# A change to a kernel

A Trainium2 kernel in raw Bass. Each change is traced through the code before it is run; then its result is given, and at the end why.

## The inputs

From the reference program:

~~~python
D_MODEL = 1024
BATCH = 1
SEQ = 512
DEPTH = 2
CTX_LEN = 256
GRID_W = 64
EPS = 1e-6
A_WIDTH = D_MODEL // 4
A_HEADS = 4
A_HEAD_DIM = A_WIDTH // A_HEADS
CHUNK = 128
B_WIDTH = D_MODEL // 2
B_HEADS = 4
B_V_DIM = B_WIDTH // B_HEADS
B_QK_DIM = B_V_DIM // 2
ROPE_AXIS_DIM = B_QK_DIM // 2
ROPE_THETA = 10000.0
Q_BLOCK = 128
C_WIDTH = D_MODEL // 4
C_CONV = 31
MIX_WIDTH = A_WIDTH + B_WIDTH + C_WIDTH
QK_COLS = B_HEADS * 2 * B_QK_DIM
COL_A = 0
COL_Q = COL_A + 2 * A_WIDTH
COL_K = COL_Q + QK_COLS
COL_V = COL_K + QK_COLS
COL_C = COL_V + B_WIDTH
IN_COLS = COL_C + 2 * C_WIDTH
D_FF = ((8 * D_MODEL // 3 + 127) // 128) * 128
FFN_CONV = 3
F32 = jnp.float32
HEAD_DIM = 64
A_HEADS_2 = 8
A_KV_HEADS = 2
A_GROUP = A_HEADS_2 // A_KV_HEADS
B_HEADS_2 = 8
NA_ROWS = 8
NA_COLS = 16
MLA_HEADS = 16
MLA_Q_LORA = 768
MLA_KV_LORA = 256
MLA_NOPE_DIM = 64
MLA_ROPE_DIM = 32
MLA_V_DIM = 64
D_FF_2 = 2816
CONV_WIDTH = 3
N_MOD = 6
DEEPNORM_ALPHA = (2 * DEPTH) ** 0.25
def setup_inputs(seed=0):
    out = dict(first_inputs(seed))
    for name, value in second_inputs(seed + 1).items():
        if name != "x":
            out[name + "_2"] = value
    return out
def setup_inputs(seed=0):
    import zlib
    import numpy as np
    out = dict(_drawn_inputs(seed))
    spreads = {}
    factors = {'ln_v_g': 3.447,
     'ln_v_b': 7.989,
     'b_s': 7.976,
     'q_norm_g': 6.572,
     'k_norm_g': 6.123,
     'subln_g': 2.703,
     'conv_b': 8.0,
     'ln_c_g': 4.355,
     'ln_c_b': 8.0,
     'ffn_conv_b': 5.193,
     'ctx_2': 8.0,
     'c_ctx_2': 4.069,
     'l0_q_gain_2': 8.0,
     'l0_k_gain_2': 8.0,
     'l0_rpb_2': 6.536,
     'l0_ln1_b_2': 2.817,
     'l0_conv_b_2': 8.0,
     'l0_ln2_b_2': 2.819,
     'l1_cq_gain_2': 8.0,
     'l1_ckv_gain_2': 8.0,
     'l1_w_uq_2': 5.805,
     'l1_ln1_b_2': 2.945,
     'l1_conv_b_2': 36.073,
     'l1_ln2_b_2': 2.876}
    for name, (base, spread) in spreads.items():
        noise = np.random.default_rng([zlib.crc32(name.encode()), seed]).standard_normal(out[name].shape)
        drawn = base * np.exp(spread * noise) if base else spread * noise
        out[name] = __import__('jax').numpy.asarray(drawn.astype(out[name].dtype))
    for name, factor in factors.items():
        out[name] = (out[name] * factor).astype(out[name].dtype)
    return out
~~~

## The kernel

This version passes the check below. Parts that the changes do not touch are left out, as marked.

~~~python
import math
from contextlib import ExitStack, contextmanager
import numpy as np
import concourse.bass as bass
from concourse import mybir
ALU = mybir.AluOpType
ACT = mybir.ActivationFunctionType
AX = mybir.AxisListType
F32 = mybir.dt.float32
F32R = mybir.dt.float32r
P = 128
D = 1024
DC = D // P
LAT, CTX = 512, 256
TOK = LAT + CTX
NTC = TOK // P
GRID_W = 64
EPS = 1e-6
FFC = 22
HFF = FFC // 2
# ... lines 21 to 43 left out
    row, col = (pos // GRID_W).astype(np.float32), (pos % GRID_W).astype(np.float32)
# ... lines 45 to 64 left out
        self.t0 = None
# ... lines 66 to 68 left out
def build(nc, d, out):
# ... lines 70 to 72 left out
        x.t0 = sum(y.n for y in lin)
        lin.append(x)
        return x
    layers = []
    for blk in range(2):
# ... lines 78 to 126 left out
    with ctx:
# ... lines 128 to 138 left out
        X = place("X", [P, DC, TOK])
        hh0 = at[0]
        HH = place("HH", [P, DC, TOK], F32R)
        HL = place("HL", [P, DC, TOK], F32R)
        big0 = at[0]
        BIG = place("BIG", [P, 22 * TOK])
        big = lambda c: BIG[:, c * TOK:(c + 1) * TOK]
# ... lines 146 to 158 left out
        TMP = [place(f"TMP{i}", [P, TOK]) for i in range(3)]
        CST = place("CST", [P, CONST_COLS])
        PCOL = place("PCOL", [P, 2, P])
        MODS = [place(f"MOD{i}", [P, 2, 48]) for i in range(2)]
        MUL = place("MUL", [P, 2, 2, DC])
# ... lines 164 to 166 left out
        LAM = SM[:, 0:8]
# ... lines 168 to 203 left out
        HLF = place("HLF", [P, DC, TOK], F32, hh0 + DC * TOK * 4)
# ... lines 205 to 219 left out
        PS = [bank(f"PS{i}") for i in range(4)]
        LIN = PS[0:2]
        STAT, AUX = PS[2], PS[3]
        biasd = nc.dram_tensor("bias_rows", (64, 120 * 32), F32, kind="Internal").ap()
        def sem(name):
            return ctx.enter_context(nc.semaphore(name))
        class S:
# ... lines 227 to 229 left out
            tile_free = sem("tile_free")
# ... lines 231 to 238 left out
            act_step = sem("act_step")
            dve_step = sem("dve_step")
# ... lines 241 to 264 left out
            mean_in = sem("mean_in")
            mean_done = sem("mean_done")
            centered = sem("centered")
# ... lines 268 to 270 left out
            alpha_done = sem("alpha_done")
            gains_ready = sem("gains_ready")
# ... lines 273 to 280 stand in the diff
            qk_ready = sem("qk_ready")
            mix_in = sem("mix_in")
            mix_hi = sem("mix_hi")
            mix_ready = sem("mix_ready")
# ... lines 285 to 315 left out
            squares = sem("squares")
# ... lines 317 to 350 left out
            def seen(self, sem, n=1, lag=0):
                self.taken[sem] = self.taken.get(sem, 0) + n
                return max(self.taken[sem] - lag, 0)
            def one(self, sem, at=None):
                if at is None:
                    self.made[sem] = self.made.get(sem, 0) + 1
                    at = self.made[sem]
                self.last = (sem, at)
                return 1
        PARAMS = {}
        for li, L in enumerate(layers):
# ... lines 362 to 388 left out
        def par(li, n, c=0, parts=slice(0, P)):
# ... lines 390 to 402 left out
        for half in range(2):
# ... lines 404 to 434 left out
        def norm_chunks(name):
            return {"G": (2, 3), "C": (16, 17)}.get(name) or (qk_chunk(name),)
        def norm_toks(name, T):
            return TOK if name[0] == "K" else T
        def par_bank(n):
# ... lines 440 to 445 stand in the diff
        MOD_ACC = AUX[:, 0:256]
        def mod_columns(n0, n1):
            return AUX[:, 256 + n0:256 + n1]
        lead_next = {x.t0 + x.n: y.lead for x, y in zip(lin, lin[1:])}
        def tiles(x, body):
            for j in range(x.n):
                body(j, x.t0 + j, j % 2)
        def up_place(up, j, s):
            return AUX if up.lead and j == 2 else LIN[s % 2]
# ... lines 455 to 478 left out
        def attention_groups(L):
            blk, l = L["blk"], L["l"]
# ... lines 481 to 510 left out
        before = dict(steps=0, rounds=0, act=0, dve=0, halves=0, pool=0, weighed=0)
# ... lines 512 to 628 left out
        for L in layers:
# ... lines 630 to 715 left out
                sp.wait_ge(S.tile_done, L["w_out"].t0 + 1)
# ... lines 717 to 730 left out
        def _(pool):
# ... lines 732 to 776 left out
            def fill_bias():
# ... lines 778 to 784 left out
                for row in range(64):
                    u, c = row // 16, query_cols(row // 16)[row % 16]
                    start = min(max(c - 8, 0), 48)
                    split = 16 - start % 16
                    block = start // 16 - u if u < 3 else start // 48
                    for b, a, n, k in ((block, 16 - split, split, 0), (block + 1, 0, 16 - split, split)):
# ... lines 791 to 799 stand in the diff
                    pool.wait_ge(S.rope_free, w.seen(S.rope_free))
                    load_rows(2 * li + 1)
# ... lines 802 to 807 left out
                    if blk == 1 and l == 0:
                        up = layers[li - 1]["ffn"][1][0]
                        pool.wait_ge(S.tile_done, up.t0 + up.n)
                        stage_tokens(d["ctx_2"][0], CTX // P, LAT // P)
# ... lines 812 to 817 stand in the diff
                    for n, dst in enumerate((COS0, SIN0)):
                        pool.dma_start(dst[:], d["ropes"][blk, n]).then_inc(S.rope_landed, 16)
# ... lines 820 to 824 left out
                elif l == 0:
                    for n, dst in enumerate((COS, SIN)):
# ... lines 827 to 841 stand in the diff
            return e, AUX[:, 896:896 + k], SM[:, 16 + 12 * (n % 2):16 + 12 * (n % 2) + k]
        def many(grp):
            return len(grp) >= 6
        @block.tensor
        def _(pe):
# ... lines 847 to 857 left out
            def tile(t, kc, toks, hi, lo, out=None, mid=None, chunk=None, spare=False):
                slot = t % 2
                pe.wait_ge(S.hi_ready, t + 1)
                if t >= 2 and not spare:
                    pe.wait_ge(S.tile_free, t if out is not None else t - 1)
# ... lines 863 to 903 left out
            def linear(x, hi, lo, also=None, ready=None, order=range(DC), mid=None, chunk=None, spare=False, between=None):
                def body(j, t, s):
                    if j < x.lead:
                        if j == 0:
                            lead(x, hi, lo, ready, order, between)
                    else:
                        tile(t, x.kc, x.toks[j], hi, lo, None, mid and (lambda: mid(j)), None if j else chunk, spare and j == 2)
                    if also:
                        also(j)
                tiles(x, body)
# ... lines 914 to 997 left out
            def rs_read():
                if w.taken.get(S.rs_free, 0):
                    pe.wait_ge(S.rs_free, w.taken[S.rs_free])
                if w.taken.get(S.inverse_ready, 0):
                    pe.wait_ge(S.inverse_ready, w.taken[S.inverse_ready])
            def norm_parts(toks, center, chunk, full=True, summed=False):
                def statistics(n, grp):
# ... lines 1005 to 1014 left out
                    if many(grp):
                        pe.wait_ge(S.sq_added, w.seen(S.sq_added, 1 if summed else len(grp) - 1))
                        squares = [TMP[2]]
                    else:
                        first = w.taken.get(S.sq_ready, 0)
                        pe.wait_ge(S.sq_ready, w.seen(S.sq_ready, len(grp)))
                        squares = [TMP[(first + k) % 2] for k in range(len(grp))]
# ... lines 1022 to 1038 left out
            def norm(groups, toks, center, chunk, full=True, summed=False):
                rs_read()
                statistics, broadcast = norm_parts(toks, center, chunk, full, summed)
                n0 = w.made.get(S.rs_done, 0)
# ... lines 1043 to 1047 left out
            def token_sums(T, o, part, first, last_part):
                for a, m in spans(T):
                    last = mm(o[:, a:a + m], ONES[:, 0:1].to_broadcast([P, P]), part[:, a:a + m], first, last_part)
                return last
            def rms_sums(T):
                rs_read()
# ... lines 1054 to 1072 stand in the diff
                for b in batches:
                    if before := w.seen(S.turn_free, 1, 2):
                        pe.wait_ge(S.turn_free, before)
                    ps = (STAT, AUX)[turns[0] % 2]
# ... lines 1077 to 1080 left out
            def turns_read():
                if positive(w.taken.get(S.turn_free, 0)):
                    pe.wait_ge(S.turn_free, w.taken.get(S.turn_free, 0))
# ... lines 1084 to 1217 left out
            for li, L in enumerate(layers):
                blk, l, T = L["blk"], L["l"], L["T"]
# ... lines 1220 to 1258 left out
                if blk == 0:
                    def also(j):
                        if j == 2:
                            pe.wait_ge(S.lam_exp, li + 1)
                        if li == 0:
                            first_modulation(j)
                        for job in END.get(j, ()):
                            mixer_job(li, L, job)
# ... lines 1267 to 1287 left out
                if blk == 0:
# ... lines 1289 to 1297 left out
                    def head_norm(n):
# ... lines 1299 to 1302 left out
                elif l == 0:
                    pe.wait_ge(S.tile_free, L["w_in"].t0 + 18)
# ... lines 1305 to 1307 left out
                else:
# ... lines 1309 to 1317 left out
                    linear(L["w_in"], HH, HL, None, S.h_ready, mid=latent_jobs)
                    q0, k0, v0 = L["heads"][0]
                    pe.wait_ge(S.cq_ready, w.seen(S.cq_ready, 2))
                    linear(k0, CKH, CKL)
                    query_sums(n0 + 1, range(6))
                    linear(v0, CKH, CKL)
                    query_spread(n0 + 1)
                    w.seen(S.mix_hi, 4 * 2 + 2)
                    linear(L["q_rope"], CQH, CQL, None, S.cq_ready, range(6))
# ... lines 1327 to 1341 stand in the diff
                            if j in (3, 5):
                                turn_rows(2 * li + 3 + (j - 3) // 2)
                            if j == 6 and li == 0:
                                lam_sums(lam_bank(1))
                    linear(dn, MH, ML, next_layer, chunk=pair_ready)
                if li < 3:
# ... lines 1348 to 1354 stand in the diff
                for j in range(LAT // P):
                    last = pe.transpose(OUT_BANKS[j][:, c * P:(c + 1) * P], X[:, c, j * P:(j + 1) * P], IDENT)
# ... lines 1357 to 1359 left out
        def _(act):
# ... lines 1361 to 1363 left out
            EPSB = LAM[:, 7:8]
# ... lines 1365 to 1367 left out
            def split(t, s, kc):
# ... lines 1369 to 1372 left out
                act.activation(SPH[slot][:, 0:kc, :], RAW[slot][:, 0:kc, :], ACT.Copy).then_inc(S.hi_ready, 1)
# ... lines 1374 to 1380 left out
            def linear(x, evac, early=None, ahead=False):
                def body(j, t, s):
                    if x.lead and j < 2:
                        split_next(t + 1)
                    elif t + 1 < n_tiles and not (x.lead and j == 2):
                        split_next(t)
                    if early:
                        early(j)
                    if ahead:
                        split_next(t + 1)
                    evac(j, t, x.t0 + s)
                    if j == x.n - 1 and lead_next.get(t + 1) and not ahead:
                        split_next(t + 1)
                tiles(x, body)
            def squares_with(x, T, also=None):
                def evac(j, t, s):
                    if also:
                        also(j, t, s)
                    act.wait_ge(S.tile_free, t + 1)
                    act.wait_ge(*w.last)
                    act.activation(TMP[(s - x.t0) % 2][:, 0:T], X[:, j, 0:T], ACT.Square)\
                        .then_inc(S.sq_part, w.one(S.sq_part))
# ... lines 1403 to 1417 left out
            def norm(groups, toks, chunk, dim, center=False, full=True, summed=False, ahead=None):
                def root():
                    column_root(toks, dim, full)
                for grp in groups:
# ... lines 1422 to 1426 left out
                    if many(grp):
                        for k, c in enumerate(grp):
                            if center:
                                act.wait_ge(S.centered, w.seen(S.centered))
                            if k > 2:
                                act.wait_ge(S.sq_added, w.taken.get(S.sq_added, 0) + k - 2)
                            act.wait_ge(*w.last)
                            act.activation(TMP[k % 2 if k else 2][:, 0:toks], chunk(c)[:, 0:toks], ACT.Square)\
# ... lines 1435 to 1441 left out
                    for c in grp:
                        if center:
                            act.wait_ge(S.centered, w.seen(S.centered))
# ... lines 1445 to 1465 stand in the diff
                    if c >= 2:
                        act.wait_ge(S.h_ready, lows + c - 1)
                    for n, (a, m) in enumerate(spans(T)):
                        act.wait_ge(*w.last)
                        act.activation(TMP[c % 2][:, a:a + m], X[:, c, a:a + m], ACT.Identity, scale=MUL[:, k, n, c:c + 1],
                                       bias=MODS[li % 2][:, n, 24 * k + c:24 * k + c + 1]).then_inc(S.act_step, w.one(S.act_step))
                    act.wait_ge(*w.last)
                    act.activation(HH[:, c, 0:T], TMP[c % 2][:, 0:T], ACT.Copy).then_inc(S.h_hi, w.one(S.h_hi))
            def residual_scale(c, T):
                act.wait_ge(*w.last)
                act.activation(X[:, c, 0:T], X[:, c, 0:T], ACT.Identity, scale=N2[:, c:c + 1], bias=N2[:, 8 + c:9 + c])\
# ... lines 1477 to 1501 left out
            def attention(A, L):
# ... lines 1503 to 1524 left out
                def exps(n, e):
# ... lines 1526 to 1529 left out
                    for b in range(len(blocks)):
                        ex, ps, top, total = A.probs(n, e, b), A.scores(n, e, b), top_col(n, e, b), sum_col(n, e, b)
# ... lines 1532 to 1582 left out
            for li, L in enumerate(layers):
                blk, l, T = L["blk"], L["l"], L["T"]
# ... lines 1585 to 1718 left out
                elif l == 0:
                    def evac(j, t, s):
                        c = L["order"][j]
                        act.wait_ge(S.tile_done, t + 1)
                        act.wait_ge(*w.last)
                        if c < 6:
                            act.activation(big(c), LIN[s % 2][:, 0:TOK], ACT.Copy).then_inc(S.tile_free, w.one(S.tile_free, t + 1))
                        else:
                            dst = VRAW[:, c - 14, :] if c >= 14 else big(c)
                            for cols, src in by_columns(LIN[s % 2][:, 0:TOK], c):
                                last = act.activation(shaped(dst[:, cols], src), src, ACT.Copy, scale=0.125 if 10 <= c < 14 else 1.0)
                            last.then_inc(S.tile_free, w.one(S.tile_free, t + 1))
                        i = j + 1 - QK_AT
                        if 0 <= i < 5:
                            if i >= 2:
                                act.wait_ge(S.norm_used, norms_end + i - 1)
                            act.wait_ge(*w.last)
                            act.activation(TMP[i % 2][:, :], big(QK_CHUNKS[i]), ACT.Square).then_inc(S.squares, 1)
# ... lines 1737 to 1748 left out
                else:
                    def evac(j, t, s):
                        if j < DC:
                            act.wait_ge(S.gains_ready, 2)
                            residual_scale(j, T)
                        act.wait_ge(S.tile_done, t + 1)
                        toks = L["w_in"].toks[j]
                        if j < 2:
                            act.wait_ge(*w.last)
                            act.activation(RCK[:, j, :], LIN[s % 2][:, 0:TOK], ACT.Copy)\
                                .then_inc(S.tile_free, w.one(S.tile_free, t + 1))
                        elif j == 2:
                            act.wait_ge(*w.last)
                            act.activation(KR[:, :], LIN[s % 2][:, 0:TOK], ACT.Copy)\
                                .then_inc(S.tile_free, w.one(S.tile_free, t + 1))
                        else:
                            k = j - 3
                            if k > 2:
                                act.wait_ge(S.sq_added, added + k - 2)
                            act.wait_ge(*w.last)
                            act.activation(TMP[k % 2 if k else 2][:, 0:LAT], LIN[s % 2][:, 0:LAT], ACT.Square)\
                                .then_inc(S.sq_part, w.one(S.sq_part))
                            act.wait_ge(*w.last)
                            act.activation(RCQ[:, k, :], LIN[s % 2][:, 0:LAT], ACT.Copy)\
                                .then_inc(S.tile_free, w.one(S.tile_free, t + 1))
                        if j == 1:
                            for c in range(2):
                                square_single(RCK[:, c, :], TOK)
                        if j == 4:
                            for c in range(2):
                                act.wait_ge(S.mix_in, w.seen(S.mix_in))
                                act.wait_ge(*w.last)
                                act.activation(CKH[:, c, :], RCK[:, c, :], ACT.Copy).then_inc(S.mix_hi, w.one(S.mix_hi))
# ... lines 1782 to 1787 left out
                    def to(dst, toks, scale=1.0):
                        def evac(j, t, s):
                            act.wait_ge(S.tile_done, t + 1)
                            src = LIN[t % 2][:, 0:toks]
                            if dst is None:
                                act.activation(VV, src.rearrange("p (a n) -> p a n", a=3), ACT.Copy).then_inc(S.tile_free, 1)
                            else:
                                act.activation(dst[j][:, :], src, ACT.Copy, scale=scale).then_inc(S.tile_free, 1)
# ... lines 1796 to 1803 left out
                    for c in range(6):
                        act.wait_ge(S.mix_in, w.seen(S.mix_in))
                        act.wait_ge(*w.last)
                        act.activation(CQH[:, c, :], RCQ[:, c, :], ACT.Copy).then_inc(S.mix_hi, w.one(S.mix_hi))
                    linear(L["q_rope"], to(QR, LAT, MLA_SCALE))
                    linear(q0, to(QN[0:1], LAT, MLA_SCALE))
                    attention(L["attention"], L)
                if li == 2:
                    for c in range(DC):
                        act.wait_ge(*w.last)
                        act.activation(X[:, c, 0:T], X[:, c, 0:T], ACT.Copy, scale=DEEPNORM_ALPHA)\
                            .then_inc(S.alpha_done, w.one(S.alpha_done))
# ... lines 1816 to 1829 stand in the diff
                for half in range(2):
                    up, dn = L["ffn"][half]
                    def silu_or_hi(j, t, s):
                        f = j // 2
                        if j % 2 == 0:
# ... lines 1835 to 1837 left out
                            act.activation(TMP[0][:, 0:T], up_place(up, j, s)[:, 0:T], ACT.Identity, scale=par(li, "fw", FFC + fc), bias=par(li, "fb", fc))\
# ... lines 1839 to 1851 left out
                        if blk == 1 and half == 0 and 4 <= j < 4 + DC:
                            act.wait_ge(S.gains_ready, (1, 3)[li - 2])
                            residual_scale(j - 4, T)
                    linear(up, silu_or_hi)
                    if half:
                        act.preload_act_table_set(LOG_EXP)
                    def row(j, t, s):
                        if half and li == 0 and j == 7:
# ... lines 1860 to 1870 stand in the diff
            for j, half in ((3, 0), (2, 1), (3, 1)):
                act.wait_ge(S.out_turned, half + 1)
                o, ps = out_half(j, half)
                act.activation(o, ps, ACT.Copy).then_inc(S.out_copied_act, 1)
        @block.vector
        def _(dve):
# ... lines 1877 to 1895 left out
            def linear(x, evac, begin=None):
                def body(j, t, s):
                    if begin:
                        begin(j)
                    if x.lead and j < 2:
                        split(t + 2, t % 2, kc_of[t + 2])
                    elif t + 1 < n_tiles and not (x.lead and j == 2):
                        split(t + 1, (t + 1) % 2, kc_of[t + 1])
                    evac(j, t, x.t0 + s)
                    if j == x.n - 1 and lead_next.get(t + 1):
                        split(t + 2, t % 2, kc_of[t + 2])
                tiles(x, body)
            def sum_squares(grp, toks, chunk, dim, center):
# ... lines 1909 to 1915 left out
                for k, c in enumerate(grp):
                    if center:
                        dve.wait_ge(*w.last)
                        dve.scalar_tensor_tensor(out=chunk(c)[:, 0:toks], in0=AUX[:, 0:toks], scalar=-1.0 / dim, in1=chunk(c)[:, 0:toks], op0=ALU.mult, op1=ALU.add)\
                            .then_inc(S.centered, w.one(S.centered))
# ... lines 1921 to 1923 left out
            def norm(groups, toks, chunk, dim, apply, center=False, full=True, summed=False):
                for n, grp in enumerate(groups):
                    if summed:
                        pass
                    elif many(grp):
                        sum_squares(grp, toks, chunk, dim, center)
                    elif center:
                        dve.wait_ge(S.mean_done, w.seen(S.mean_done))
                        for c in grp:
                            dve.wait_ge(*w.last)
                            dve.scalar_tensor_tensor(out=chunk(c)[:, 0:toks], in0=AUX[:, 0:toks], scalar=-1.0 / dim, in1=chunk(c)[:, 0:toks], op0=ALU.mult, op1=ALU.add)\
                                .then_inc(S.centered, w.one(S.centered))
                    apply_norm(apply, grp)
            def apply_norm(apply, grp):
                dve.wait_ge(S.rs_done, w.seen(S.rs_done))
# ... lines 1939 to 1953 stand in the diff
                    dve.wait_ge(*w.last)
# ... lines 1955 to 1960 stand in the diff
                        lo(c - 1)
                lo(DC - 1)
            def residual_gains(li, name):
                part, r = PARAMS[li][0][name]
                dve.wait_ge(*w.last)
                dve.tensor_scalar(N2[:], PCOL[:, part, r:r + 16], DEEPNORM_ALPHA, None, ALU.mult).then_inc(S.gains_ready, w.one(S.gains_ready))
            def fold_norm(li, k, g, b):
                for n in range(conds_of(li, 24 * k)):
                    scale, shift = MUL[:, k, n, :], MODS[li % 2][:, n, 24 * k:24 * k + 8]
                    dve.wait_ge(*w.last)
                    dve.tensor_tensor(FOLD[:], scale, b, ALU.mult).then_inc(S.dve_step, w.one(S.dve_step))
                    dve.wait_ge(*w.last)
                    dve.tensor_tensor(shift, shift, FOLD[:], ALU.add).then_inc(S.dve_step, w.one(S.dve_step))
                    dve.wait_ge(*w.last)
                    dve.tensor_tensor(scale, scale, g, ALU.mult).then_inc(S.dve_step, w.one(S.dve_step))
            def make_h(toks, normed, which, A, B, before=None):
                def lo(c):
                    dve.wait_ge(S.h_hi, w.seen(S.h_hi))
                    dve.wait_ge(*w.last)
                    if normed is not None:
                        sp = spans(toks)
                        for n, (a, k) in enumerate(sp):
                            done = S.h_ready if n == len(sp) - 1 else S.dve_step
# ... lines 1984 to 1989 left out
                for c in range(DC):
# ... lines 1991 to 1995 left out
                    for n, (a, k) in enumerate(sp):
                        done = S.h_mid if n == len(sp) - 1 else S.dve_step
# ... lines 1998 to 2020 left out
            def attention(A, L):
# ... lines 2022 to 2064 left out
                def invert(n, e):
# ... lines 2066 to 2068 left out
                    total, inverse = sum_col(n, e, 0, k), inverse_col(n, e, 0, k)
                    done = S.r_pool if A.weighed_by_pool(n, e) else S.dve_step
# ... lines 2071 to 2136 left out
                w.last = (S.pt_dve, A.end["dve"])
            def residual(x, which, T, summed=False, squared=False, then=None):
# ... lines 2139 to 2147 stand in the diff
                    for n, (a, k) in enumerate(sp):
                        g = MODS[li % 2][:, n, which * 8 + j:which * 8 + j + 1]
                        xc = X[:, j, a:a + k]
                        last = n == len(sp) - 1
                        dve.wait_ge(*w.last)
                        done = S.tile_free if last else S.dve_step
# ... lines 2154 to 2163 stand in the diff
                        dve.wait_ge(*w.last)
                        dve.tensor_tensor(TMP[2][:, 0:T], TMP[2][:, 0:T], TMP[(s - x.t0) % 2][:, 0:T], ALU.add)\
                            .then_inc(done, w.one(done))
                    if then:
                        then(j)
                linear(x, evac)
            dve.memset(LAM, EPS).then_inc(S.eps_ready, w.one(S.eps_ready))
            dve.wait_ge(S.par_turned, w.seen(S.par_turned))
            dve.tensor_copy(PCOL[:, 1, 0:32], AUX[:, 512:544]).then_inc(S.par_copied, w.one(S.par_copied))
# ... lines 2173 to 2181 left out
            def lam_products(li):
                for n in range(2):
                    done = S.lam_in if n else S.dve_step
                    dve.wait_ge(*w.last)
                    dve.tensor_tensor(LAM[:, n:n + 1], par(li, ("lq1", "lq2")[n]), par(li, ("lk1", "lk2")[n]), ALU.mult).then_inc(done, w.one(done))
# ... lines 2187 to 2201 left out
            def mod_sums(li, half, name, j):
                for m in blocks_with(li, half, name, j):
# ... lines 2204 to 2206 left out
                    for v in range(nv):
                        done = S.mod_summed if v == nv - 1 else S.dve_step
# ... lines 2209 to 2233 left out
            for li, L in enumerate(layers):
                blk, l, T = L["blk"], L["l"], L["T"]
# ... lines 2236 to 2261 left out
                if blk == 0:
# ... lines 2263 to 2272 left out
                    def conv(n_taps):
                        for k, c in taps[done_taps[0]:done_taps[0] + n_taps]:
# ... lines 2275 to 2282 left out
                            else:
                                sp = spans(T)
                                for n, (a, m) in enumerate(sp):
                                    o = a + (PAD if n else 0)
                                    done = S.conv_ready if c == 1 and n == len(sp) - 1 else S.dve_step
# ... lines 2288 to 2403 left out
                else:
# ... lines 2405 to 2440 left out
                    def rope_q(c):
                        dve.wait_ge(S.tile_free, L["q_rope"].t0 + c + 1)
# ... lines 2443 to 2452 left out
                if blk == 1:
                    dve.wait_ge(S.alpha_done, w.seen(S.alpha_done, DC))
                    residual_gains(li, "n1g")
                residual(L["w_out"], 2, T, blk == 1, blk == 0)
                dve.wait_ge(S.tile_free, L["w_out"].t0 + 8)
                dve.wait_ge(*w.last)
                dve.memset(SM[:, 8:9], 0.0).then_inc(S.x_done, w.one(S.x_done))
                if blk == 0:
# ... lines 2461 to 2467 stand in the diff
                    f0 = half * HFF
                    def gate_or_val(j, t, s):
# ... lines 2470 to 2472 left out
                        if j % 2 == 0:
# ... lines 2474 to 2476 left out
                            for k, da, sa in ((0, 1, 0), (2, 0, 1)):
                                sp = spans(T)
                                dve.wait_ge(*w.last)
                                for n, (a, m) in enumerate(sp):
                                    last = k == 2 and n == len(sp) - 1
                                    done = S.ffn_conv if last else S.dve_step
                                    dve.wait_ge(*w.last)
                                    dve.scalar_tensor_tensor(out=g[:, a + da:a + da + m - 1], in0=ps[:, a + sa:a + sa + m - 1], scalar=tap(k), in1=g[:, a + da:a + da + m - 1], op0=ALU.mult, op1=ALU.add)\
                                        .then_inc(done, w.one(done))
                            dve.wait_ge(*w.last)
                            dve.memset(SM[:, 14:15], 0.0).then_inc(S.tile_free, w.one(S.tile_free, t + 1))
# ... lines 2488 to 2502 left out
                    def next_layer(j):
# ... lines 2504 to 2506 left out
                        if j == 4:
                            if blk == 1:
# ... lines 2509 to 2511 left out
                                dve.tensor_copy(NEXT[:], PCOL[:, part, r:r + 16]).then_inc(S.dve_step, w.one(S.dve_step))
# ... lines 2513 to 2524 left out
                    if blk == 1 and half == 0:
                        dve.wait_ge(S.alpha_done, w.seen(S.alpha_done, DC))
                    residual(dn, 5, T, blk == 1 and half == 1, li == 0 and half == 1, next_layer)
                if li == 0:
                    lam_weight(1)
                dve.wait_ge(S.tile_free, L["ffn"][1][1].t0 + 8)
# ... lines 2531 to 2538 stand in the diff
                dve.wait_ge(S.out_turned, half + 1)
                o, ps = out_half(j, half)
                dve.tensor_copy(o, ps).then_inc(S.out_copied_dve, 1)
_OUT = (1, LAT, D)
# ... lines 2543 to 2561 left out
~~~

## The check

Each version is built for the chip and then run in the instruction-level simulator with its race detector on. The run must end, and the outputs must be finite and agree with the reference within bounds. A version can fail by a data race, a semaphore race, a deadlock, NaN or inf, wrong values, a read of memory that it has not written, or a refusal by the build. The simulator fills memory that was never written with NaN and refuses most reads of bytes that still belong to an earlier tile.

## Change 1, to the kernel above

~~~diff
--- before.py
+++ after.py
@@ -273,8 +273,12 @@
             token_var = sem("token_var")
             inverse_ready = sem("inverse_ready")
             sq_single = sem("sq_single")
-            pool_pair = sem("pool_pair")
-            dve_pair = sem("dve_pair")
+            squares_in = sem("squares_in")
+            token_squares = sem("token_squares")
+            shift_squared = sem("shift_squared")
+            shift_copied = sem("shift_copied")
+            shifted = sem("shifted")
+            var_ready = sem("var_ready")
             x_done = sem("x_done")
             turned = sem("turned")
             turn_free = sem("turn_free")
@@ -440,6 +444,10 @@
             return (AUX if n < 3 else STAT)[:, 512:1024]
         def lam_bank(li):
             return AUX[:, 0:2]
+        def square_place(x, c):
+            return (big if x.name == "w_out" else lambda k: HLF[:, k, :])(c % 7)
+        def shift_place(x):
+            return LIN[x.t0 % 2]
         squares_end, norms_end = 2 * len(SQUARES), 2 * len(NORMS)
         def inverse_place(li, name):
             return TMP[squares_at(li, name)[-1] % 2]
@@ -791,9 +799,10 @@
                         if n:
                             pool.dma_start(flat[row, b, :, a:a + n], rpb[:, start - c + 15 + k:start - c + 15 + k + n],
                                            allow_slow_non_contiguous=n == 1).then_inc(S.bias_made, 16)
-            def add_pair(T):
-                pool.wait_ge(S.sq_single, w.seen(S.sq_single, DC) - 3)
-                pool.tensor_tensor(HLF[:, 3, 0:T], HLF[:, 3, 0:T], HLF[:, 4, 0:T], ALU.add).then_inc(S.pool_pair, 1)
+            def shift_chunks(T):
+                pool.wait_ge(S.shift_copied, w.seen(S.shift_copied))
+                for c in range(2, DC):
+                    pool.tensor_tensor(X[:, c, 0:T], X[:, c, 0:T], HLF[:, 7, 0:T], ALU.add).then_inc(S.shifted, 1)
             for li, L in enumerate(layers):
                 blk, l = L["blk"], L["l"]
                 if li:
@@ -812,6 +821,8 @@
                     dn = layers[li - 1]["ffn"][1][1]
                     pool.wait_ge(S.mod_summed, 48 * li)
                     pool.wait_ge(S.tile_done, dn.t0 + dn.n)
+                    if li == 3:
+                        shift_chunks(TOK)
                 else:
                     pool.wait_ge(S.mod_done, 16)
                 if blk == 0:
@@ -827,15 +838,14 @@
                         pool.dma_start(dst[:], d["ropes"][blk, n]).then_inc(S.rope_landed, 16)
                 else:
                     pool.dma_start(RTB[:], d["ropes"][2].rearrange("n p t -> p n t")).then_inc(S.rope_landed, 16)
-                    add_pair(layers[li - 1]["T"])
                 if blk == 1 and l == 0:
                     pool.wait_ge(S.kv_in, w.seen(S.kv_in))
                     pool.dma_start(KSW[0:64, :], big(4)[64:128, :]).then_inc(S.swap_landed, 16)
                     pool.dma_start(KSW[64:128, :], big(4)[0:64, :]).then_inc(S.swap_landed, 16)
                 attention(L["attention"])
                 if blk == 1:
-                    add_pair(L["T"])
-            add_pair(LAT)
+                    shift_chunks(L["T"])
+            shift_chunks(LAT)
         def norm_cols(n, toks, full):
             e = 1 if full else 2
             k = toks // P * e
@@ -1054,19 +1064,21 @@
                 pe.wait_ge(S.sq_added, w.seen(S.sq_added))
                 token_sums(T, STAT, TMP[2], True, True).then_inc(S.token_var, 1)
                 w.seen(S.inverse_ready)
-            def layer_norm_sums(T):
-                rs_read()
+            def first_mean(T):
                 pe.wait_ge(S.mean_in, w.seen(S.mean_in))
                 token_sums(T, AUX, TMP[0], True, True).then_inc(S.mean_done, w.one(S.mean_done))
-                squared = w.taken.get(S.sq_single, 0)
-                w.seen(S.sq_single, DC)
-                for c in (0, 1, 2, 5):
-                    pe.wait_ge(S.sq_single, squared + c + 1)
-                    token_sums(T, STAT, HLF[:, c, :], c == 0, False)
-                pe.wait_ge(S.pool_pair, w.seen(S.pool_pair))
-                token_sums(T, STAT, HLF[:, 3, :], False, False)
-                pe.wait_ge(S.dve_pair, w.seen(S.dve_pair))
-                token_sums(T, STAT, HLF[:, 6, :], False, True).then_inc(S.token_var, 1)
+            def layer_norm_sums(x, T):
+                rs_read()
+                shift = shift_place(x)
+                pe.wait_ge(S.tile_free, x.t0 + 7)
+                pe.wait_ge(S.mean_in, w.seen(S.mean_in))
+                token_sums(T, shift, TMP[0], True, False)
+                pe.wait_ge(S.squares_in, w.seen(S.squares_in))
+                token_sums(T, STAT, TMP[2], True, False)
+                pe.wait_ge(S.centered, w.seen(S.centered, DC))
+                token_sums(T, shift, X[:, 7, :], False, True).then_inc(S.mean_done, w.one(S.mean_done))
+                pe.wait_ge(S.sq_single, w.seen(S.sq_single, DC))
+                token_sums(T, STAT, square_place(x, 7), False, True).then_inc(S.token_squares, 1)
                 w.seen(S.inverse_ready)
             def turn_chunks(batches):
                 rs_read()
@@ -1327,15 +1339,23 @@
                     linear(q0, CQH, CQL)
                     rs_read()
                     attention(L["attention"], L)
-                linear(L["w_out"], HH, HL, None, S.mix_ready, (0, 1, 6, 7, 2, 3, 4, 5), between=head_norm if blk == 0 else None)
+                def mean_after(j):
+                    if j == 2:
+                        first_mean(T)
+                linear(L["w_out"], HH, HL, mean_after if blk == 1 else None, S.mix_ready, (0, 1, 6, 7, 2, 3, 4, 5), between=head_norm if blk == 0 else None)
                 pe.wait_ge(S.tile_free, L["w_out"].t0 + 8)
-                (rms_sums if blk == 0 else layer_norm_sums)(T)
+                if blk == 0:
+                    rms_sums(T)
+                else:
+                    layer_norm_sums(L["w_out"], T)
                 for half in range(2):
                     up, dn = L["ffn"][half]
                     linear(up, HH, HL, None, S.h_ready, spare=up.lead)
                     def pair_ready(k):
                         pe.wait_ge(S.ffn_lo, w.seen(S.ffn_lo))
                     def next_layer(j):
+                        if blk == 1 and half and j == 2:
+                            first_mean(T)
                         if half and li < 3:
                             if j == 3:
                                 rs_read()
@@ -1348,7 +1368,7 @@
                     pe.wait_ge(S.par_copied, 2 * li + 5)
                 pe.wait_ge(S.tile_free, L["ffn"][1][1].t0 + 8)
                 if blk == 1:
-                    layer_norm_sums(T)
+                    layer_norm_sums(L["ffn"][1][1], T)
             rs_read()
             for c in range(DC):
                 pe.wait_ge(S.final_x, c + 1)
@@ -1445,21 +1465,34 @@
                         square_single(chunk(c), toks)
                     act.wait_ge(S.sq_used, w.taken[S.sq_used])
                     root()
-            def inverse_root(T):
-                act.wait_ge(S.token_var, w.seen(S.token_var))
+            def inverse_root(T, var):
                 act.wait_ge(*w.last)
-                act.activation(TMP[2][:, 0:T], STAT[:, 0:T], ACT.Ln, scale=1.0 / D, bias=EPSB).then_inc(S.act_step, w.one(S.act_step))
+                act.activation(TMP[2][:, 0:T], var[:, 0:T], ACT.Ln, scale=1.0 / D, bias=EPSB).then_inc(S.act_step, w.one(S.act_step))
                 act.wait_ge(*w.last)
                 act.activation(TMP[2][:, 0:T], TMP[2][:, 0:T], ACT.Exp, scale=-0.5).then_inc(S.inverse_ready, w.one(S.inverse_ready))
             def rms_inverse(T):
                 w.seen(S.sq_added)
-                inverse_root(T)
-            def layer_norm_inverse(T):
-                for c in range(DC):
-                    act.wait_ge(S.centered, w.seen(S.centered))
-                    act.wait_ge(*w.last)
-                    act.activation(HLF[:, c, 0:T], X[:, c, 0:T], ACT.Square).then_inc(S.sq_single, w.one(S.sq_single))
-                inverse_root(T)
+                act.wait_ge(S.token_var, w.seen(S.token_var))
+                inverse_root(T, STAT)
+            def square_centered(x, T, c):
+                act.wait_ge(S.centered, w.seen(S.centered))
+                act.wait_ge(*w.last)
+                act.activation(square_place(x, c)[:, 0:T], X[:, c, 0:T], ACT.Square).then_inc(S.sq_single, w.one(S.sq_single))
+            def squares_behind(x, T, also=None):
+                def evac(j, t, s):
+                    if also:
+                        also(j, t, s)
+                    for c in {4: (0, 1), 5: (2, 3, 4), 6: (5,), 7: (6,)}.get(j, ()):
+                        square_centered(x, T, c)
+                return evac
+            def layer_norm_inverse(x, T):
+                shift = shift_place(x)
+                square_centered(x, T, 7)
+                act.wait_ge(S.mean_done, w.seen(S.mean_done, 2))
+                act.activation(TMP[1][:, 0:T], shift[:, 0:T], ACT.Square, scale=D ** -0.5).then_inc(S.shift_squared, 1)
+                act.activation(HLF[:, 7, 0:T], shift[:, 0:T], ACT.Copy, scale=-1.0 / D).then_inc(S.shift_copied, 1)
+                act.wait_ge(S.var_ready, w.seen(S.var_ready))
+                inverse_root(T, TMP[2])
             def make_h_normed(T, li, k):
                 for c in range(DC):
                     act.wait_ge(S.h_mid, w.seen(S.h_mid))
@@ -1816,14 +1849,14 @@
                 if blk == 0:
                     linear(L["w_out"], squares_with(L["w_out"], T))
                 else:
-                    linear(L["w_out"], lambda j, t, s: None)
+                    linear(L["w_out"], squares_behind(L["w_out"], T))
                 act.wait_ge(S.x_done, w.seen(S.x_done))
                 w.toks = T
                 if blk == 0:
                     rms_inverse(T)
                     make_h(shift_of(1))
                 else:
-                    layer_norm_inverse(T)
+                    layer_norm_inverse(L["w_out"], T)
                     lows = 8 * (2 * li + 1)
                     make_h_normed(T, li, 1)
                 act.preload_act_table_set(SILU)
@@ -1860,11 +1893,13 @@
                             lam_exp()
                     if li == 0 and half == 1:
                         linear(dn, squares_with(dn, T, row))
+                    elif half:
+                        linear(dn, squares_behind(dn, T, row) if blk == 1 else row)
                     else:
                         linear(dn, row)
                 if blk == 1:
                     act.wait_ge(S.x_done, w.seen(S.x_done))
-                    layer_norm_inverse(T)
+                    layer_norm_inverse(L["ffn"][1][1], T)
             for c in range(DC):
                 act.wait_ge(S.final_mid, c + 1)
                 act.activation(X[:, c, 0:LAT], X[:, c, 0:LAT], ACT.Identity, scale=par(3, "n2g", c), bias=par(3, "n2b", c)).then_inc(S.final_x, 1)
@@ -1939,15 +1974,50 @@
                 apply(grp, STAT)
                 dve.wait_ge(*w.last)
                 dve.memset(SM[:, 15:16], 0.0).then_inc(S.rs_free, w.one(S.rs_free))
-            def center_chunks(T):
+            def center_chunk(c, T):
+                dve.wait_ge(*w.last)
+                dve.scalar_tensor_tensor(out=X[:, c, 0:T], in0=AUX[:, 0:T], scalar=-1.0 / 256, in1=X[:, c, 0:T], op0=ALU.mult, op1=ALU.add)\
+                    .then_inc(S.centered, w.one(S.centered))
+            def add_up(o, a, b, done):
+                dve.wait_ge(*w.last)
+                dve.tensor_tensor(o, a, b, ALU.add).then_inc(done, w.one(done))
+            def center_behind(x, T, j):
+                total, squares = TMP[0][:, 0:T], TMP[2][:, 0:T]
+                if j == 1:
+                    add_up(total, X[:, 0, 0:T], X[:, 1, 0:T], S.mean_in)
+                if j == 3:
+                    dve.wait_ge(S.mean_done, w.seen(S.mean_done))
+                for c in {3: (0, 1), 4: (2, 3, 4), 5: (5,), 6: (6,), 7: (7,)}.get(j, ()):
+                    center_chunk(c, T)
+                if j == 5:
+                    add_up(total, X[:, 2, 0:T], X[:, 3, 0:T], S.dve_step)
+                    add_up(total, total, X[:, 4, 0:T], S.dve_step)
+                    dve.wait_ge(S.sq_single, w.seen(S.sq_single, 4))
+                    add_up(squares, square_place(x, 0)[:, 0:T], square_place(x, 1)[:, 0:T], S.dve_step)
+                    for c in (2, 3):
+                        add_up(squares, squares, square_place(x, c)[:, 0:T], S.dve_step)
+                if j == 6:
+                    for c in (5, 6):
+                        add_up(total, total, X[:, c, 0:T], S.mean_in if c == 6 else S.dve_step)
+                    for c in (4, 5, 6):
+                        dve.wait_ge(S.sq_single, w.seen(S.sq_single))
+                        add_up(squares, squares, square_place(x, c)[:, 0:T], S.squares_in if c == 6 else S.dve_step)
+            def finish_mean(x, T):
+                w.seen(S.sq_single)
                 dve.wait_ge(S.mean_done, w.seen(S.mean_done))
-                for c in range(DC):
+                for c in range(2):
+                    if c:
+                        dve.wait_ge(S.shift_squared, w.seen(S.shift_squared))
+                        dve.wait_ge(S.token_squares, w.seen(S.token_squares))
+                        dve.wait_ge(*w.last)
+                        dve.tensor_tensor(TMP[2][:, 0:T], STAT[:, 0:T], TMP[1][:, 0:T], ALU.subtract).then_inc(S.var_ready, w.one(S.var_ready))
                     dve.wait_ge(*w.last)
-                    dve.scalar_tensor_tensor(out=X[:, c, 0:T], in0=AUX[:, 0:T], scalar=-1.0 / D, in1=X[:, c, 0:T], op0=ALU.mult, op1=ALU.add)\
-                        .then_inc(S.centered, w.one(S.centered))
-                dve.wait_ge(S.sq_single, w.seen(S.sq_single, DC))
-                dve.tensor_tensor(HLF[:, 6, 0:T], HLF[:, 6, 0:T], HLF[:, 7, 0:T], ALU.add).then_inc(S.dve_pair, w.one(S.dve_pair))
+                    dve.scalar_tensor_tensor(out=X[:, c, 0:T], in0=shift_place(x)[:, 0:T], scalar=-1.0 / D, in1=X[:, c, 0:T], op0=ALU.mult, op1=ALU.add)\
+                        .then_inc(S.dve_step, w.one(S.dve_step))
                 dve.wait_ge(S.inverse_ready, w.seen(S.inverse_ready))
+            def mean_finished(c):
+                if c >= 2:
+                    dve.wait_ge(S.shifted, w.seen(S.shifted))
             def make_h_normed(T):
                 def lo(c):
                     dve.wait_ge(S.h_hi, w.seen(S.h_hi))
@@ -1955,6 +2025,7 @@
                     dve.tensor_tensor(HL[:, c, 0:T], TMP[c % 2][:, 0:T], HH[:, c, 0:T].bitcast(F32), ALU.subtract)\
                         .then_inc(S.h_ready, w.one(S.h_ready))
                 for c in range(DC):
+                    mean_finished(c)
                     dve.wait_ge(*w.last)
                     dve.tensor_tensor(X[:, c, 0:T], X[:, c, 0:T], TMP[2][:, 0:T], ALU.mult).then_inc(S.h_mid, w.one(S.h_mid))
                     if c:
@@ -2139,9 +2210,6 @@
                 if squared:
                     dve.wait_ge(*w.last)
                     dve.memset(TMP[2][:, 0:T], 0.0).then_inc(S.dve_step, w.one(S.dve_step))
-                if summed:
-                    dve.wait_ge(*w.last)
-                    dve.memset(TMP[0][:, 0:T], 0.0).then_inc(S.dve_step, w.one(S.dve_step))
                 def evac(j, t, s):
                     dve.wait_ge(S.tile_done, t + 1)
                     sp = spans(T)
@@ -2154,10 +2222,7 @@
                         dve.scalar_tensor_tensor(out=xc, in0=LIN[s % 2][:, a:a + k], scalar=g, in1=xc, op0=ALU.mult, op1=ALU.add)\
                             .then_inc(done, w.one(done, t + 1 if last else None))
                     if summed:
-                        done = S.mean_in if j == DC - 1 else S.dve_step
-                        dve.wait_ge(*w.last)
-                        dve.tensor_tensor(TMP[0][:, 0:T], TMP[0][:, 0:T], X[:, j, 0:T], ALU.add)\
-                            .then_inc(done, w.one(done))
+                        center_behind(x, T, j)
                     if squared:
                         done = S.sq_added if j == DC - 1 else S.dve_step
                         dve.wait_ge(S.sq_part, w.seen(S.sq_part))
@@ -2461,7 +2526,7 @@
                     dve.wait_ge(S.inverse_ready, w.seen(S.inverse_ready))
                     make_h(T, TMP[2], 1, A(1), B(1))
                 else:
-                    center_chunks(T)
+                    finish_mean(L["w_out"], T)
                     make_h_normed(T)
                 for half in range(2):
                     up, dn = L["ffn"][half]
@@ -2531,8 +2596,9 @@
                 if blk == 1:
                     dve.wait_ge(*w.last)
                     dve.memset(SM[:, 8:9], 0.0).then_inc(S.x_done, w.one(S.x_done))
-                    center_chunks(T)
+                    finish_mean(L["ffn"][1][1], T)
             for c in range(DC):
+                mean_finished(c)
                 dve.wait_ge(*w.last)
                 dve.tensor_tensor(X[:, c, 0:LAT], X[:, c, 0:LAT], TMP[2][:, 0:LAT], ALU.mult).then_inc(S.final_mid, w.one(S.final_mid))
             for j, half in ((0, 0), (1, 0), (2, 0), (0, 1), (1, 1)):
~~~

### Trace

1. Hunks in order.
- Semaphores: `pool_pair` and `dve_pair` go; `squares_in`, `token_squares`, `shift_squared`, `shift_copied`, `shifted` and `var_ready` come.
- `square_place(x, c)` is `big(c % 7)` for `w_out`, else `HLF[:, c % 7, :]`. `shift_place(x)` is `LIN[x.t0 % 2]`.
- Pool: `shift_chunks` replaces `add_pair`. It adds `HLF[:, 7]` to `X[:, 2..7]`, and is called early in layer 3, after each block-1 attention, and at the end.
- PE: `first_mean` writes AUX after tile 2. `layer_norm_sums` opens two groups, in `shift` and STAT.
- ACT: squares are taken during the linear. `shift` goes to `TMP[1]` and `HLF[:, 7]`. `inverse_root` reads `TMP[2]`.
- DVE: `center_behind`, `finish_mean` and `mean_finished` are new; the `TMP[0]` memset and running sum are removed.

2. Arithmetic. `total = X0 + X1` summed over 128 partitions covers 256 features, which matches `-1.0 / 256`. After centring by that mean, chunks 0 and 1 sum to zero per token. So `shift` = sum of chunks 2..6 (`TMP[0]`) plus `X[:, 7]` is the full remaining sum S. The variance numerator is sumsq − S²/D, and `Square` with `scale=D ** -0.5` gives S²/D. The formula is right.

3. Counts per norm.
- `mean_in`: DVE increments at j=1 and j=6; PE waits once in `first_mean` and once in `layer_norm_sums`.
- `mean_done`: PE increments twice; DVE takes 1+1, ACT takes 2.
- `centered`: 2+3+1+1+1 = 8; ACT takes 8, PE takes `DC` = 8.
- `sq_single`: ACT makes 2+3+1+1+1 = 8; DVE takes 4+3+1, PE takes 8.
- `shifted`: Pool makes 6 per norm, 24 over four norms. DVE `make_h_normed` (twice) and the last loop take 18. The six of layer 2's second norm must be taken at the start of layer 3, in lines that are left out.
- PE now advances `sq_single` by 8 and `centered` by 8 per norm. `centered` is new on PE here, but every engine advances by 8, so the totals agree.

4. Deadlock inside the linear? Let t0 be the first tile. DVE at j=3 needs `mean_done`; PE issues `first_mean` after tile 2, needing only `mean_in` from DVE j=1. ACT `evac(4)` needs `centered` 1..2 from DVE j=3, and it comes after `split_next(t0+4)`. ACT `evac(5)` needs DVE j=4. DVE j=5 needs four squares, supplied by ACT j=4 and j=5. DVE j=6 needs square 6, from ACT `evac(7)`, which needs `centered` of chunk 6; `center_chunk(6)` precedes that wait in j=6. ACT's splits before `evac(7)` depend on PE tiles up to about t0+6, whose frees come before. The chain has no cycle.

5. `shift` bank. Tile j lands in `LIN[(x.t0 + j % 2) % 2]`, so tile 6 uses `LIN[x.t0 % 2]`. Callers wait `tile_free >= t0 + 8` before `layer_norm_sums`, so that bank has been read. `shift` and STAT are different tensors, so the two open groups do not clear each other's bits if they sit in separate banks.

6. Readers of `shift` after `mean_done`. ACT:
`act.wait_ge(S.mean_done, w.seen(S.mean_done, 2))`, then `Square` of `shift[:, 0:T]` incrementing `shift_squared`, then `Copy` of `shift[:, 0:T]` incrementing `shift_copied`.
DVE: `dve.wait_ge(S.mean_done, ...)`, then for c=0 directly `scalar_tensor_tensor(in0=shift_place(x)[:, 0:T])`.
Is the c=0 read kept apart from ACT's reads? Its only other wait is `w.last`, a DVE semaphore. Both engines start on the same increment and read the same PSUM banks on all 128 partitions. For c=1, DVE waits `shift_squared`, and ACT's `Copy` starts right after that increment, so those may overlap too. The Trainium skill, "PSUM — Partial Sum Buffer", states that two engines on one bank and quadrant at once raise a collision, and that ScalarE read against VectorE read is included. This pair is unordered on every schedule. It is read against read, so it counts only as a bank conflict.

7. `TMP[1]` write by ACT. Earlier `TMP[1]` readers finished before the linear, and ACT reaches the write after `x_done`. DVE reads it after `shift_squared`. The next ACT write of `TMP[1]` is in `make_h_normed`, after `var_ready`. Ordered.

8. `TMP[2]`. PE reads it after `squares_in`. DVE overwrites it after `token_squares`, which is incremented by a later matmul; matmuls complete in program order. ACT reads it after `var_ready`. The j=1 overwrite of `TMP[0]` and the j=5 one: PE's `first_mean` read completes before `mean_done`, which DVE waited at j=3. Closed.

9. `square_place(x, 7)` equals slot 0. DVE read slot 0 at j=5; ACT rewrites it after `centered` 8 from DVE j=7, with `w.last` waits chaining the DVE instructions. PE reads it after `sq_single` 8. For `w_out`, `big(0..6)` is written during the linear; whether `big` is free then depends on omitted lines, although `w_out` reads `HH`/`HL`. For `dn`, `HLF` aliases `HL`, and `dn` reads `MH`/`ML`.

10. `HLF[:, 7]`. ACT writes it after `mean_done`, which follows all `w_out` matmuls. Pool reads it after `shift_copied` six times. DVE writes `HL[:, 7]` in `lo(7)`, after `mean_finished(7)` has waited for all six `shifted`. Pool writes `X[:, 7]` after `shift_copied`; PE's read of `X[:, 7]` produced `mean_done`, and ACT's `Square` of it precedes in ACT's FIFO queue. DVE's reads of `X[:, 2..6]` precede `mean_in`. Closed.

11. Next writer of `shift`. PE's up linear waits `h_hi` before its first matmul, which follows DVE's reads and `inverse_ready` from ACT, issued after its `Copy`. Closed for the first norm.

12. AUX. `first_mean` writes `AUX[:, 0:T]` at j=2, and DVE reads it through j=7. In `dn`, half 1, li=2, PE runs `turn_rows(7)` at j=3 and `turn_rows(8)` at j=5. `par_bank(n)` for n ≥ 3 is `STAT[:, 512:1024]`, not AUX, and STAT's sum starts later. `MOD_ACC` and `mod_columns` sit in `AUX[:, 0:256]` and above; whether they are used in layer 2 at all rests on omitted lines. `up_place` uses AUX for tile 2 of the up linear, earlier than `dn`.

13. Start of layer 3. Pool's `shift_chunks(TOK)` writes `X[:, 2..7]` and reads `HLF[:, 7]`. The diff adds `mean_finished` to `make_h_normed` and the final loop only. `lows = 8 * (2 * li + 1)` and the `k` argument show that ACT has a k=0 form. Whether DVE calls `make_h_normed` at the start of layer 3 is not printed. T: layer 2's `finish_mean` uses its T; Pool uses TOK, consistent with `add_pair(layers[li - 1]["T"])` if that T is 768.

14. Weighing. The counts balance, no cycle appears, the operands are legal and the formula holds. The fault visible in the printed lines is step 6: ACT and DVE read the `shift` banks with nothing ordering them, first in layer 2's norm after `w_out`. AUX reuse and Pool's writes to X rest on omitted lines and would fail the same way. The forecast is a data race by PSUM bank conflict, with real doubt over whether a read-against-read pair is flagged.

Verdict before the run: it fails with a data race (chance of passing: 42 in 100).

### Result

The version failed with a data race.

~~~text
PsumBankConflict: PSUM bank conflict (core 0): DVE READ(PS0) and the earlier Activation READ(PS0) both use PSUM bank 0, partitions 0-31, and nothing orders them: the earlier instruction is Activation instruction #1074 and engine DVE is only synchronized with Activation instructions through #1071.
Prior Instruction I-24376 : ACT Activation out=[dt.float32@HLF_114_set+5376:[[6144, 128], [1, 768]]] in=[dt.float32@PS0_set:[[1024, 128], [1, 768]], 0, -0.0009765625, 0] func=ActivationFunctionType.Copy  update:S[shift_copied]++1
Current Instruction I-30617 : DVE TensorScalarPtr wait:S[x_done]>=3 out=[dt.float32@X_49_set:[[6144, 128], [1, 768]]] in=[dt.float32@PS0_set:[[1024, 128], [1, 768]], -0.0009765625, dt.float32@X_49_set:[[6144, 128], [1, 768]]] op0=AluOpType.mult reverse0=False op1=AluOpType.add reverse1=False apply_transpose=False is_tensor_scalar_addr=False is_scalar_tensor_tensor=True is_tensor_tensor_scan=False negate_second_output=False  update:S[dve_step]++1
~~~

## Trying a fix

Step 6 found this pair: the DVE read of PS0 into chunk 0 of X against Activation #1074, the `Copy` that raises `shift_copied`, while DVE is synchronized through #1071 only. `finish_mean` must wait for both ACT reads before its own first read.

~~~diff
--- before.py
+++ after.py
@@ -2006,7 +2006,8 @@
                 w.seen(S.sq_single)
                 dve.wait_ge(S.mean_done, w.seen(S.mean_done))
+                dve.wait_ge(S.shift_squared, w.seen(S.shift_squared))
+                dve.wait_ge(S.shift_copied, w.seen(S.shift_copied))
                 for c in range(2):
                     if c:
-                        dve.wait_ge(S.shift_squared, w.seen(S.shift_squared))
                         dve.wait_ge(S.token_squares, w.seen(S.token_squares))
                         dve.wait_ge(*w.last)
~~~

Both DVE reads of `shift` now follow ACT's `Square` and `Copy`. ACT needs only `centered` and `mean_done` to reach them, so no cycle arises, and each norm adds one to each semaphore and takes one on DVE. What remains is what the first fault may hide: AUX use during the linears, `big` slots, and Pool's writes to X at the start of layer 3, all resting on left-out lines. Chance of passing: 77 in 100.

The patched version passed the check.

The run confirms that ordering both DVE reads behind ACT's `Square` and `Copy` cures the fault in the simulator; the patched version was not run on a chip. DVE's chunk 0 gives up its overlap with ACT's reads. The cause's "must wait" is too strong: either engine's reads may come first, so ACT's two reads could wait for DVE's instead, if the waits made no cycle. "ACT needs only `centered` and `mean_done`" omits `x_done`, which DVE raises before `finish_mean`. The remaining risks were guesses at left-out lines.

## Why change 1 failed

The deciding rule is in the Trainium skill, "PSUM — Partial Sum Buffer": two engines on one bank and quadrant at once collide, reads against reads included. The same page says colliding readers mostly get wrong data and the run ends with status 1004, so on a chip the results would likely be wrong when the reads overlap. Before the change, `center_chunks` read AUX and `inverse_root` read STAT, which are different tensors.

The trace in hindsight. Step 6 decided it, and it holds. The result settles the doubt in step 14: the checker does flag a read-against-read pair. In step 8 the reason given covers only the overwrite of `TMP[0]` at j=5: the one at j=1 comes before the read that this `mean_done` reports, so it rests on earlier waits. Step 6 also raised c=1 against ACT's `Copy`; the patched version orders that read too.

Steps 3, 9, 12 and 13 rested on left-out lines, and step 5 left open whether the banks are separate. The patched version changes only `finish_mean`, so the `shifted` count at layer 3, the use of `big`, the AUX reuse and Pool's writes to X drew no complaint in the simulator.

To carry over. When a change gives one PSUM result a reader on ScalarE and another on VectorE, check that they use different banks or quadrants, or that one read is ordered after the other's completion, by a direct wait or a chain of waits. A shared wait on the producer's semaphore does not separate them, and two engines' reads of one bank and quadrant collide when they overlap.
